# A change to a kernel

A Trainium2 kernel in Tile. Each change is traced through the code before it is run; then its result is given, and at the end why.

## The inputs

From the reference program:

~~~python
D_MODEL = 1024
BATCH = 1
SEQ = 1024
DEPTH = 2
DEC_BATCH = 8
DEC_SEQ = 4
PAST_LEN = 8192
PAGE_SIZE = 128
N_MIXERS = 2
GLA_HEADS = 4
GLA_DK = D_MODEL // 2
GLA_DV = D_MODEL
GLA_DK_HEAD = GLA_DK // GLA_HEADS
GLA_DV_HEAD = GLA_DV // GLA_HEADS
GLA_GATE_RANK = 16
GLA_TAU = 16.0
GLA_CHUNK = 64
GLA_IN = 2 * GLA_DK + 2 * GLA_DV + GLA_GATE_RANK
CONV_WIDTH = 3
D_FF = 4 * D_MODEL
N_GLA = (DEPTH + 1) // 2
N_CONV = DEPTH // 2
ALPHA = (2 * DEPTH) ** 0.25
BETA = (8 * DEPTH) ** -0.25
LN_EPS = 1e-5
RMS_EPS = 1e-6
kernel_name = "gla_shortconv_hybrid_step"
_drawn_inputs = setup_inputs
def setup_inputs(seed: int = 0) -> dict:
    key = jax.random.key(seed)
    ks = jax.random.split(key, 20)
    nrm = jax.random.normal
    f32 = jnp.float32
    return {
        "x_prompt": nrm(ks[0], (BATCH, SEQ, D_MODEL), f32),
        "x_sample": nrm(ks[1], (DEC_BATCH, DEC_SEQ, D_MODEL), f32),
        "state_gla": 0.5 * nrm(ks[2], (N_GLA, DEC_BATCH, GLA_HEADS, GLA_DK_HEAD, GLA_DV_HEAD), f32),
        "state_conv": nrm(ks[3], (N_CONV, DEC_BATCH, CONV_WIDTH - 1, D_MODEL), f32),
        "gla_w_in": nrm(ks[4], (N_GLA, D_MODEL, GLA_IN), f32) * D_MODEL ** -0.5,
        "gla_w_gate_up": nrm(ks[5], (N_GLA, GLA_GATE_RANK, GLA_DK), f32) * GLA_GATE_RANK ** -0.5,
        "gla_b_gate": 0.1 * nrm(ks[6], (N_GLA, GLA_DK), f32),
        "gla_norm_g": 1.0 + 0.01 * nrm(ks[7], (N_GLA, GLA_HEADS, GLA_DV_HEAD), f32),
        "gla_w_o": nrm(ks[8], (N_GLA, GLA_DV, D_MODEL), f32) * (GLA_DV ** -0.5 * BETA),
        "conv_w_in": nrm(ks[9], (N_CONV, D_MODEL, 3 * D_MODEL), f32) * D_MODEL ** -0.5,
        "conv_w_conv": nrm(ks[10], (N_CONV, CONV_WIDTH, D_MODEL), f32) * CONV_WIDTH ** -0.5,
        "conv_w_out": nrm(ks[11], (N_CONV, D_MODEL, D_MODEL), f32) * (D_MODEL ** -0.5 * BETA),
        "mlp_w_up": nrm(ks[12], (DEPTH, D_MODEL, D_FF), f32) * D_MODEL ** -0.5,
        "mlp_w_down": nrm(ks[13], (DEPTH, D_FF, D_MODEL), f32) * (D_FF ** -0.5 * BETA),
        "ln1_g": 1.0 + 0.01 * nrm(ks[14], (DEPTH, D_MODEL), f32),
        "ln1_b": 0.01 * nrm(ks[15], (DEPTH, D_MODEL), f32),
        "ln2_g": 1.0 + 0.01 * nrm(ks[16], (DEPTH, D_MODEL), f32),
        "ln2_b": 0.01 * nrm(ks[17], (DEPTH, D_MODEL), f32),
    }
def setup_inputs(seed=0):
    import zlib
    import numpy as np
    out = dict(_drawn_inputs(seed))
    spreads = {}
    factors = {'gla_norm_g': 25.161, 'ln1_g': 3.602, 'ln1_b': 3.472, 'ln2_g': 3.824, 'ln2_b': 10.027}
    for name, (base, spread) in spreads.items():
        noise = np.random.default_rng([zlib.crc32(name.encode()), seed]).standard_normal(out[name].shape)
        drawn = base * np.exp(spread * noise) if base else spread * noise
        out[name] = __import__('jax').numpy.asarray(drawn.astype(out[name].dtype))
    for name, factor in factors.items():
        out[name] = (out[name] * factor).astype(out[name].dtype)
    return out
~~~

## The kernel

This version passes the check below. Parts that the changes do not touch are left out, as marked.

~~~python
import math
from contextlib import ExitStack
import concourse.bass as bass
import concourse.tile as tile
from concourse import mybir
from concourse.masks import make_identity
from concourse._compat import with_exitstack
F32 = mybir.dt.float32
F32R = mybir.dt.float32r
U8 = mybir.dt.uint8
AF = mybir.ActivationFunctionType
ALU = mybir.AluOpType
PSUM = bass.MemoryType.PSUM
P = 128
D = 1024
KC = D // P
# ... lines 17 to 20 left out
NTOK = SEQ + NS
TGS = [(0, 384), (384, 384), (768, 288)]
TT = [(t * P, P) for t in range(8)] + [(SEQ, NS)]
H = 4
DK = 128
DV = 256
# ... lines 27 to 29 left out
DFF = 4096
ALPHA = 4 ** 0.25
LN_EPS = 1e-5
RMS_EPS = 1e-6
RINGW = 384
NRING = 8
KB = 1
PE_GHZ = 2.24
WARM = 8
D_VAR, D_RSTD, D_FIN = 6000, 500, 1000
NW = 4
# ... lines 41 to 46 stand in the diff
UP = (1, 2, 5, 6, 3, 7, 4)
DOWN = (7, 1, 6, 4, 2, 5, 3)
def f32(ap):
    return ap.bitcast(F32)
@with_exitstack
def hybrid_step(ctx, tc, x_prompt, x_sample, state_gla, state_conv, gla_w_in, gla_w_gate_up, gla_b_gate,
                gla_norm_g, gla_w_o, conv_w_in, conv_w_conv, conv_w_out, mlp_w_up, mlp_w_down,
                ln1_g, ln1_b, ln2_g, ln2_b,
                y_prompt, y_sample, gla_p, gla_s, conv_p, conv_s):
    nc = tc.nc
    V, A, G, PE = nc.vector, nc.scalar, nc.gpsimd, nc.tensor
    count = [0]
    const = ctx.enter_context(tc.tile_pool(name="const", bufs=1))
# ... lines 60 to 66 stand in the diff
    small = glac.enter_context(tc.tile_pool(name="small", bufs=2))
    def nm(s):
        count[0] += 1
        return f"{s}{count[0]}"
    def ps():
        return psp.tile([P, 512], F32, tag="ps", name=nm("ps"))
    def ring():
        return ringp.tile([P, RINGW], F32, tag="ring", name=nm("ring"))
    def raw():
        return rawp.tile([P, D], F32, tag="raw", name=nm("raw"))
    identity = const.tile([P, 144], F32, name="identity")
    ident = identity[:, :P]
    cbuf = const.tile([P, 384], F32, name="cbuf")
    make_identity(nc, ident)
    eps = const.tile([P, 2], F32, name="eps")
    epst = {e: eps[:, i:i + 1] for i, e in enumerate((LN_EPS, RMS_EPS))}
# ... lines 83 to 88 left out
    XH = [gx.tile([P, KC, n], F32R, name=f"XH{i}") for i, (_, n) in enumerate(TGS)]
    XL = [gx.tile([P, KC, n], F32R, name=f"XL{i}") for i, (_, n) in enumerate(TGS)]
    xs = gx.tile([P, KC, NS], F32, name="xs")
    zflat = zp.tile([P, KC * NTOK], F32, name="Z")
    Z = zflat.rearrange("p (k n) -> p k n", n=NTOK)
    ACC = [Z[:, :, t0:t0 + n] for t0, n in TGS]
    gconst = glac.enter_context(tc.tile_pool(name="gconst", bufs=1))
# ... lines 96 to 109 left out
    V.tensor_tensor(mask_sf.rearrange("p (s l) -> p s l", l=LSEQ),
                    mask_f[:NS, :NS].rearrange("p (s l) -> p s l", l=LSEQ),
                    blk.unsqueeze(2).to_broadcast([NS, NSEQ, LSEQ]), op=ALU.mult)
# ... lines 113 to 139 left out
    def add(src, shape, centered=False):
        units.append((src, shape, centered))
    for h in range(H):
        for base in (0, 512):
            add(wi[:, :, base + h * DK:base + (h + 1) * DK], [KC, P])
        for half in range(2):
            add(wi[:, half * 4:half * 4 + 4, 1024 + h * DV:1024 + (h + 1) * DV], [4, DV])
        for m in range(2):
            c0 = 2048 + h * DV + m * P
            add(wi[:, :, c0:c0 + P], [KC, P])
        for m in range(2):
            r0 = h * DV + m * P
            add(gla_w_o[0, r0:r0 + P, :], [KC, P], True)
# ... lines 153 to 155 left out
    def issue():
        if issued[0] >= len(units):
            return
        src, shape, centered = units[issued[0]]
        r = raw()
        rv = r.rearrange("p (a b) -> p a b", b=shape[1])
        if len(src.shape) == 2:
            src = src.rearrange("p (a b) -> p a b", b=shape[1])
        nc.sync.dma_start(rv, src)
        if shape == [4, DV]:
            raw_v.append(rv)
        hi = wp.tile([P, D], F32R, tag="whi", name=nm("whi"))
        lo = wp.tile([P, D], F32R, tag="wlo", name=nm("wlo"))
        if centered:
            mean = small.tile([P, 1], F32, tag="wmean", name=nm("wmean"))
            A.activation(hi, r, AF.Identity, accum_out=mean)
            V.tensor_scalar(mean, mean, -1.0 / D, None, op0=ALU.mult)
            A.activation(hi, r, AF.Identity, bias=mean)
            V.scalar_tensor_tensor(lo, r, mean, f32(hi), op0=ALU.add, op1=ALU.subtract)
        else:
            A.copy(hi, r)
            V.tensor_sub(lo, r, f32(hi))
        issued[0] += 1
        ready.append((hi.rearrange("p (a b) -> p a b", b=shape[1]), lo.rearrange("p (a b) -> p a b", b=shape[1])))
    def take():
        return ready.pop(0)
    clock = [0.0]
    later = []
    def cost(n, passes):
        clock[0] += passes * (n / PE_GHZ + 3.0)
    def after(key, *steps):
        later.append([clock[0] + steps[0][0], key, list(steps)])
    def run_one(chain):
        chain[2].pop(0)[1]()
        if chain[2]:
            chain[0] = clock[0] + chain[2][0][0]
        else:
            later.remove(chain)
    def tick():
        for chain in list(later):
            while chain[2] and chain[0] <= clock[0]:
                run_one(chain)
    def need(key):
        for chain in list(later):
            while chain[1] == key and chain[2]:
                run_one(chain)
    def mm(out, w, x, start=True, stop=True):
        PE.matmul(out, w, x, start=start, stop=stop)
        cost(out.shape[-1], 4)
    def mm3(out, wh, wl, xh, xl, first, last):
        PE.matmul(out, wh, xh, start=first, stop=False)
        PE.matmul(out, wh, xl, start=False, stop=False)
        PE.matmul(out, wl, xh, start=False, stop=last)
        cost(out.shape[-1], 3)
    def proj(unit, tg):
        wh, wl = unit
        n = TGS[tg][1]
        need(("x", tg))
        acc = ps()
        for k in range(KC):
            mm3(acc[:, :n], wh[:, k, :], wl[:, k, :], XH[tg][:, k, :], XL[tg][:, k, :], k == 0, k == KC - 1)
        tick()
        return acc
    def accumulate(us, hs, tg, first=False, last=None):
        n = TGS[tg][1]
        z = ACC[tg]
        while last is not None and tg in waiting:
            need(("centered", waiting[0]))
        sums = [None, None]
        nl = normed(tg) if last is not None else 0
        for m in range(KC):
# ... lines 227 to 234 stand in the diff
                V.tensor_add(z[:, m, :], z[:, m, :], acc[:, :n])
            if nl:
                sq = ring()
                A.activation(sq[:, :nl], z[:, m, :nl], AF.Square)
                e = 0 if m in (5, 7) else 1
                if sums[e] is None:
                    sums[e] = sq
                else:
                    (V, G)[e].tensor_add(sums[e][:, :nl], sums[e][:, :nl], sq[:, :nl])
            tick()
        if nl:
            layer_norm(tg, sums, *last)
    def normed(tg):
        return max(0, min(TGS[tg][1], TH - TGS[tg][0]))
    table = [None]
    def explog():
        if table[0] != "explog":
            tc.keep_in_program_order(A.preload_act_table_set("natural_log_exp_and_others"))
            table[0] = "explog"
    def rstd_of(var_ps, n, eps, scale=1.0, out=None):
        y = ring()
        explog()
        A.activation(y[:, :n], var_ps[:, :n], AF.Ln, scale=scale, bias=epst[eps])
        v = ring()
        V.tensor_scalar(v[:, :n], var_ps[:, :n], scale, eps, op0=ALU.mult, op1=ALU.add)
        A.activation(y[:, :n], y[:, :n], AF.Exp, scale=-0.5)
        t = ring()
        V.tensor_mul(t[:, :n], y[:, :n], y[:, :n])
        V.scalar_tensor_tensor(t[:, :n], t[:, :n], -0.5, v[:, :n], op0=ALU.mult, op1=ALU.mult)
        out = y if out is None else out
        V.scalar_tensor_tensor(out[:, :n], t[:, :n], 1.5, y[:, :n], op0=ALU.add, op1=ALU.mult)
        return out
    def mean_over(src, n):
        hi = ringp.tile([P, RINGW], F32R, tag="ring", name=nm("ring"))
        lo = ringp.tile([P, RINGW], F32R, tag="ring", name=nm("ring"))
        V.tensor_copy(hi[:, :n], src[:, :n])
        V.tensor_sub(lo[:, :n], src[:, :n], f32(hi[:, :n]))
        def product():
            out = ps()
            PE.matmul(out[:, :n], ones_r, hi[:, :n], start=True, stop=False)
            PE.matmul(out[:, :n], ones_r, lo[:, :n], start=False, stop=True)
            cost(n, 2)
            return out
        return product
    def layer_norm(tg, sums, pg, pb):
        n = normed(tg)
        z = ACC[tg][:, :, :n]
        box = {}
        def split():
            V.tensor_add(sums[0][:, :n], sums[0][:, :n], sums[1][:, :n])
            box["mean"] = mean_over(sums[0], n)
        def var():
# ... lines 287 to 303 stand in the diff
        if len(waiting) == 1:
            center_next()
    def center_next():
        tg = waiting[0]
        n = TGS[tg][1]
        z = ACC[tg]
        box = {}
        def total():
            need(("x", tg))
            s = box["s"] = cbuf
            G.tensor_add(s[:, :n], z[:, 0, :], z[:, 1, :])
            for k in range(2, KC):
                G.tensor_add(s[:, :n], s[:, :n], z[:, k, :])
        def split():
            box["mean"] = mean_over(box["s"], n)
        def mean():
            box["mu"] = box["mean"]()
        def less(k):
            pair = z[:, k:k + 2, :]
            V.tensor_tensor(pair, pair, box["mu"][:, :n].unsqueeze(1).to_broadcast([P, 2, n]), op=ALU.subtract)
        def done():
            waiting.pop(0)
            if waiting:
                center_next()
        after(("centered", tg), (1000, total), (9000, split), (1500, mean), (500, lambda: less(0)),
              *[(1000, lambda k=k: less(k)) for k in range(2, KC, 2)], (0, done))
    staged = []
    def load_x(t):
# ... lines 332 to 335 left out
        else:
            xr = raw()
            nc.sync.dma_start(xr[:tn, :], x_sample.rearrange("s l d -> (s l) d"))
        staged.append(xr)
    def transpose_x(t):
        t0, tn = TT[t]
        tg, off = t // 3, (t % 3) * P
        for kk in range(0, KC, 4):
            pt = ps().rearrange("p (k t) -> p k t", t=P)
            for k in range(4):
                PE.transpose(pt[:, k, :tn], staged[t][:tn, (kk + k) * P:(kk + k + 1) * P], ident[:tn, :tn])
            hi = XH[tg][:, kk:kk + 4, off:off + tn]
            A.copy(hi, pt[:, :, :tn])
            V.tensor_sub(XL[tg][:, kk:kk + 4, off:off + tn], pt[:, :, :tn], f32(hi))
    start = ctx.enter_context(ExitStack())
    start.enter_context(tc.manual_schedule(engines={mybir.EngineType.PE, mybir.EngineType.Activation,
                                                    mybir.EngineType.DVE}))
    wgl = ring()[:, :KC * RANK].rearrange("p (k r) -> p k r", r=RANK)
    idle = ps()
    for _ in range(WARM):
        PE.matmul(idle[:, :P], ones_d, ones_d, start=True, stop=True)
# ... lines 357 to 368 left out
    pqk = [proj(uqk[0], 0)]
    for t in range(3, 6):
        transpose_x(t)
    wg2 = ringp.tile([P, RINGW], F32R, tag="ring", name="wg2")[:, :KC * 2 * RANK].rearrange("p (k r) -> p k r", k=KC)
    V.tensor_copy(wg2[:, :, 0:RANK], wgl)
    V.tensor_sub(wg2[:, :, RANK:], wgl, f32(wg2[:, :, 0:RANK]))
    pqk.append(proj(uqk[1], 0))
    for t in range(6, 9):
        transpose_x(t)
    par_rows = raw()
# ... lines 379 to 385 left out
    col = {}
# ... lines 387 to 392 left out
        col[name] = row
        row += r
    par = const.tile([P, row], F32, name="par")
# ... lines 396 to 399 left out
    with tc.tile_pool(name="gp", bufs=3) as gp:
        def gt(tag, shape, bufs=3, dt=F32):
# ... lines 402 to 404 left out
        def low_rank(tg):
            n = TGS[tg][1]
            pg = ps()
# ... lines 408 to 412 left out
            V.tensor_sub(gl[tg][32:64, :], pg[:32, :n], f32(gl[tg][0:32, :]))
            A.copy(gl[tg][64:96, :], f32(gl[tg][0:32, :]))
        def gate(h, tg):
            n = TGS[tg][1]
            zp = ps()
            PE.matmul(zp[:, :n], w_gate[:, h * DK:(h + 1) * DK], gl[tg], start=True, stop=True)
            cost(n, 1)
            bias = par[:, col["b_gate"] + h:col["b_gate"] + h + 1]
            a = ring()
            explog()
            A.activation(a[:, :n], zp[:, :n], AF.Abs, bias=bias)
            mn = ring()
            V.tensor_scalar(mn[:, :n], zp[:, :n], bias, 0.0, op0=ALU.add, op1=ALU.min)
            A.activation(a[:, :n], a[:, :n], AF.Exp, scale=-1.0)
            A.activation(a[:, :n], a[:, :n], AF.Ln, bias=1.0)
            V.tensor_sub(mn[:, :n], mn[:, :n], a[:, :n])
            b = gt("b", [P, 384])
            for s0, s1, c in segments(tg):
                r0 = 0 if c == CH else 384
                V.tensor_tensor_scan(b[:, s0:s1], reset[:, r0:r0 + s1 - s0], mn[:, s0:s1], 0.0, op0=ALU.mult,
                                     op1=ALU.add)
            return b
        def queries_keys(h, tg, b, uq, uk, dec):
            n = TGS[tg][1]
            pq = pqk.pop(0) if pqk else proj(uq, tg)
            eb = ring()
            explog()
            A.activation(eb[:, :n], b[:, :n], AF.Exp, scale=1.0 / TAU)
            enb = ring()
            A.activation(enb[:, :n], b[:, :n], AF.Exp, scale=-1.0 / TAU)
            ekl = ring()
            last = gt("last", [P, 6], 2)
            d0 = tg * 6
            for s0, s1, c in segments(tg):
# ... lines 447 to 451 left out
                if c == CH:
                    ends = last[:, 0:nch]
                    V.tensor_copy(ends, b3[:, :, c - 1])
                    e2 = ends.rearrange("p (t c) -> p t c", c=2)
                    V.tensor_tensor(e2[:, :, 0], e2[:, :, 0], e2[:, :, 1], op=ALU.add)
                V.tensor_tensor(ekl[:, s0:s1].rearrange("p (c t) -> p c t", t=c),
                                ends.unsqueeze(2).to_broadcast([P, nch, c]), b3, op=ALU.subtract)
            A.activation(ekl[:, :n], ekl[:, :n], AF.Exp, scale=1.0 / TAU)
            q_ = gt("g", [P, 384], 9)
            V.scalar_tensor_tensor(q_[:, :n], pq[:, :n], DK ** -0.5, eb[:, :n], op0=ALU.mult, op1=ALU.mult)
            pk = pqk.pop(0) if pqk else proj(uk, tg)
# ... lines 463 to 472 left out
            V.tensor_tensor(qx[:, :nt * P].rearrange("p (c t) -> p c t", t=CH),
                            q_[:, :nt * P].rearrange("p (c t) -> p c t", t=CH),
                            fac[:, :2 * nt].unsqueeze(2).to_broadcast([P, 2 * nt, CH]), op=ALU.mult)
            return q_, k_, kk_, qx
        def rms(h, tg, o):
            n = TGS[tg][1]
# ... lines 479 to 482 left out
                A.activation(box["b"][:, :n], o[:, 1, :n], AF.Square)
                (V if tg == 2 else G).tensor_add(box["a"][:, :n], box["a"][:, :n], box["b"][:, :n])
            def split():
                box["mean"] = mean_over(box["a"], n)
            def var():
                box["var"] = box["mean"]()
            def norm():
                rstd = rstd_of(box["var"], n, RMS_EPS, D // DV)
                for m in range(2):
                    ncol = col["norm_g"] + h * 2 + m
# ... lines 493 to 501 stand in the diff
            sr = ring()
            A.activation(sr[:, :n], pr[:, :n], AF.Silu)
# ... lines 504 to 510 stand in the diff
        def core(h, qkk, uv, dec, o):
            state = {"S": None}
            dec2 = gt("dec2", [P, 8], 2)
            d3 = dec[:, 0:16].rearrange("p (t c) -> p t c", c=2)
            V.tensor_tensor(dec2, d3[:, :, 0], d3[:, :, 1], op=ALU.mult)
            def early(t):
                tg, off, tn = t // 3, (t % 3) * P, TT[t][1]
                sl = slice(off, off + tn)
                q_, k_, kk_, qx = qkk[tg]
                pk2 = ps()
                if t < 8:
                    PE.transpose(pk2[:, :P], kk_[:, sl], ident)
# ... lines 523 to 525 left out
                else:
                    kk4 = ring()[:, :P]
                    V.tensor_copy(kk4.rearrange("p (g t) -> p g t", g=4),
                                  kk_[:, sl].unsqueeze(1).to_broadcast([P, 4, NS]))
                    PE.transpose(pk2[:, :P], kk4, ident)
                    k2t = ring()[:, :2 * P]
                    for j in range(2):
                        V.tensor_scalar(k2t[:, j * P:(j + 1) * P], pk2[:, :P], seq[:, j:j + 1], None, op0=ALU.mult)
                psc = ps()
                mm(psc[:tn, :tn], k_[:, sl], q_[:, sl])
                if t < 8:
                    st = sT[t % 2]
                    V.copy_predicated(st, mask_p, psc[:, :P])
                    px = ps()
                    mm(px[:, :CH], k_[:, sl], qx[:, off + CH:off + P])
                    A.copy(st[0:CH, CH:P], px[:CH, :CH])
# ... lines 542 to 545 left out
            def sample_values():
                pv = ps()
                for half in range(2):
                    w = raw_v.pop(0)
                    for g in range(4):
                        PE.matmul(pv[g * NS:(g + 1) * NS, :DV], xs[:, half * 4 + g, :], w[:, g, :], start=half == 0,
                                  stop=half == 1)
                cost(DV, 8)
                v4 = gt("v4", [P, DV], 1)
                A.copy(v4, pv[:, :DV])
                return v4
            def values(t):
                tg, off, tn = t // 3, (t % 3) * P, TT[t][1]
                sl = slice(off, off + tn)
                pv = ps()
                if t == 8:
                    mm(pv[:NS, :DV], rep4, v4)
                else:
                    for k in range(KC):
                        wh, wl = uv[k // 4]
                        mm3(pv[:tn, :DV], XH[tg][:, k, sl], XL[tg][:, k, sl], wh[:, k % 4, :], wl[:, k % 4, :], k == 0,
                            k == KC - 1)
                vt = gt("vt", [P, DV], 2)
                if t == 8:
                    for g in range(4):
                        (V.tensor_copy, A.copy)[g % 2](vt[g * NS:(g + 1) * NS, :], pv[:NS, :DV])
                else:
                    A.copy(vt[:tn, :], pv[:tn, :DV])
                tick()
                return vt
            def chunks(t, k2t, st, vt):
                tg, off = t // 3, (t % 3) * P
                qx = qkk[tg][3]
                pkv = ps()
# ... lines 580 to 584 left out
                po = [ps(), ps()]
                for m in range(2):
                    mm(po[m][:, :P], vt[:, m * P:(m + 1) * P], st, stop=S is None)
                    if S is not None:
# ... lines 589 to 597 left out
            def sample(k2t, st, vt):
# ... lines 599 to 612 left out
                def outputs():
                    x = box.pop()
                    po = ps()
                    for m in range(2):
                        ms = slice(m * P, (m + 1) * P)
# ... lines 618 to 621 left out
                    after(("states",), (STEP, products), *[(STEP, lambda j=j: state(j)) for j in range(2)])
                def products():
                    box.extend(ps() for _ in range(4))
# ... lines 625 to 628 left out
                def state(j):
                    for g in range(4):
                        S = s0[j][:, g, :]
                        V.scalar_tensor_tensor(S, S, dec[:, 16 + 4 * j + g:17 + 4 * j + g],
                                               box[g][:, j * DV:(j + 1) * DV], op0=ALU.mult, op1=ALU.add)
                    nc.gpsimd.dma_start(gla_s[0, 4 * j:4 * j + 4, h].rearrange("s p v -> p s v"), s0[j])
                after(("sample",), (0, inter), (2000, outputs))
# ... lines 636 to 641 left out
            for t in range(9):
                if t == 5:
                    for half in range(2):
                        s0.append(raw().rearrange("p (s v) -> p s v", v=DV))
# ... lines 646 to 662 left out
        for tg in range(3):
            low_rank(tg)
        bs = [gate(0, tg) for tg in range(2)]
        start.close()
        held = None
        edge = ctx.enter_context(ExitStack())
        for h in range(H):
# ... lines 670 to 672 left out
            for tg in range(3):
                qkk.append(queries_keys(h, tg, bs[tg], uq, uk, dec))
                if tg == 0 and held is not None:
                    held()
                if (h, tg) == (0, 1):
                    bs.append(gate(0, 2))
            if h == 0:
# ... lines 680 to 682 left out
                for tg, (t0, n) in enumerate(TGS):
                    for k in range(KC):
                        G.tensor_add(ACC[tg][:, k, :], f32(XH[tg][:, k, :]), f32(XL[tg][:, k, :]))
# ... lines 686 to 691 left out
            ur = [take(), take()]
            uo = [take(), take()]
            last = h == H - 1
            hs = []
            def out(tg, hs=hs, uo=uo, h=h, last=last):
                accumulate(uo, hs[tg], tg, first=h == 0, last=(col["ln1g"], col["ln1b"]) if last else None)
                if tg == 2:
                    issue()
                    issue()
            for tg in range(3):
# ... lines 702 to 707 stand in the diff
                    issue()
                if not last:
                    if tg > 0:
                        out(tg - 1)
# ... lines 712 to 730 stand in the diff
    z2 = work.tile([P, KC * NTOK], F32, name="Z2")
    Z2 = z2.rearrange("p (k n) -> p k n", n=NTOK)
    SB = work.tile([P, NB, 512], F32, name="SB")
    cst = cbuf[:, 0:KC * 16].rearrange("p (j s) -> p j s", s=16)
    cnew = cbuf[:, KC * 16:KC * 34].rearrange("p (j s) -> p j s", s=18)
    HQ = {}
    def quads(p_, *qs):
        for q in qs:
            HQ[q] = [p_.tile([P, TH], F32, name=nm(f"H{q}_")) for s in range(NB)]
    quads(hp, 11, 22)
    quads(htop, 21, 12)
# ... lines 742 to 757 stand in the diff
        w = src.shape[-1]
        A.copy(hi[:, :w], src)
        V.tensor_sub(lo[:, :w], src, f32(hi[:, :w]))
        return hi, lo
    def load(queue, dst, src, **kw):
        if len(src.shape) == 3:
            dst = dst.rearrange("p (a b) -> p a b", b=src.shape[2])
        queue.dma_start(dst, src, **kw)
    def tq(t, i, j, k):
        return t[:, i * 4 + k, j * TH:(j + 1) * TH]
    def product(out, wh, wl, bh, bl, first, last, tiles=(0, 1), at=0, nt=NT, parts=(0, 1, 2)):
        for i, (w, b) in ((i, ((wh, bh), (wh, bl), (wl, bh))[i]) for i in parts):
            for n in tiles:
                c = at + n * 512
                PE.matmul(out[:, c:c + nt], w, b[:, n * nt:(n + 1) * nt], start=first and i == 0,
                          stop=last and i == parts[-1])
                cost(nt, 1)
    class Unit:
        def __init__(self, quad, plan, slot, *where, own=None):
            kind, self.blocks, self.leads = plan
            self.quad, self.slot, self.where = quad, slot, where or ("w", 3)
            self.sums = kind != "raw"
# ... lines 780 to 784 left out
            self.issued, self.parts, self.dst = 0, None, own
        def ready(self):
            return self.behind is None or self.behind.parts is not None
        def issue(self):
            i, b = self.issued, self.blocks[self.issued]
            self.issued += 1
            if self.dst is None:
                self.dst = SB[:, self.slot, :] if self.sums else wt()
            if b == "SB":
                self.reads.issue_all()
            src = SB[:, self.slot, :] if b == "SB" else self.quad(b)
            if i == 0 and self.fresh:
                load(nc.sync, self.dst, src)
            else:
                load(nc.gpsimd, self.dst, src, accum_op=ALU.add)
        def issue_all(self):
            while self.issued < len(self.blocks):
                self.issue()
        def split(self):
            self.issue_all()
# ... lines 805 to 810 stand in the diff
        s, v, y, t = (room[:, i, :] for i in range(4))
        box = {}
        def square(k):
            if k == 0:
                V.memset(t[:, 0:P], 1.0 / D)
                A.activation(s, z[:, 0, :], AF.Square)
            else:
                sq = tt()
                A.activation(sq, z[:, k, :], AF.Square)
                V.tensor_add(s, s, sq)
        def var():
            pv = box["var"] = ps2()
            for n in range(2):
                mm(pv[:, n * 512:n * 512 + NT], t[:, 0:P], s[:, n * NT:(n + 1) * NT])
        def rstd_():
            p = cols(box["var"])
            V.tensor_scalar(two(v), p, LN_EPS, None, op0=ALU.add)
            A.activation(two(y), p, AF.Ln, bias=epst[LN_EPS])
            A.activation(y, y, AF.Exp, scale=-0.5)
            V.tensor_mul(t, y, y)
            V.scalar_tensor_tensor(t, t, -0.5, v, op0=ALU.mult, op1=ALU.mult)
            V.scalar_tensor_tensor(y, t, 1.5, y, op0=ALU.add, op1=ALU.mult)
        def finish(zk, k, *rs):
            for c, r in rs:
                V.tensor_mul(zk[:, c], zk[:, c], r)
            g, b = (par[:, col[c] + k:col[c] + k + 1] for c in ("ln1g", "ln1b"))
            if k % 2:
                A.activation(zk, zk, AF.Identity, scale=g, bias=b)
            else:
                V.tensor_scalar(zk, zk, g, b, op0=ALU.mult, op1=ALU.add)
        def first(k):
            finish(Z[:, k, 0:TH], k, (slice(0, 384), cbuf), (slice(384, TH), identity))
            if k == KC - 1:
                make_identity(nc, ident)
        def second(k):
            finish(z[:, k, :], k, (slice(0, TH), y))
        after(("x", 1), *[(100, lambda k=k: first(k)) for k in range(4, KC)])
        after(("x", 2), (3000, lambda: square(0)), *[(100 * (k % 2), lambda k=k: square(k)) for k in range(1, KC)],
              (100, var), (100, rstd_),
              *[(100 * (k not in (3, 5)), lambda k=k: second(k)) for k in range(KC)])
    in_sb = {}
    ONE, TWO, SUM, ON1, ON2 = (11000,), (15000, 9000), (21000, 14000), (12000,), (17000, 9000)
    WUP = {1: ("raw", (11,), ONE), 2: ("raw", (12,), ONE), 5: ("sum", (21, 22), SUM), 6: ("on", (11,), ON1),
           3: ("on", (12,), ON1), 7: ("sum", (11, 21), SUM), 4: ("raw", (22,), ONE)}
    WDOWN = {7: ("raw", (11, 21), TWO), 1: ("raw", (11,), ONE), 6: ("raw", (11, "SB"), TWO), 4: ("raw", (22,), ONE),
             2: ("raw", (12,), ONE), 5: ("on", (), ()), 3: ("on", (11, 12), ON2)}
    EARLY = ("sum", (21, 22), SUM)
    OWN = ("raw", ("SB", 11, 12), (64000, 54000, 48000))
    steps = []
    def step(prep, work_, done, n=0, units=()):
        steps.append((prep, work_, done, n * 122, units))
    def hook(fn):
        step(None, None, fn)
    def up(x, pairs, relu):
        def blocks(prod, box):
            if prod == 1:
                return [split(tq(x, 0, 0, k), TH, "b", 5) for k in range(4)]
            if prod == 2:
                return [split(tq(x, 1, 0, k), TH, "b", 5) for k in range(4)]
            if prod == 3:
                return [split(tq(x, 1, 1, k), TH, "b", 5) for k in range(4)]
            out = []
            for k in range(4):
# ... lines 874 to 888 left out
                out.append(split(t, TH, "b", 5))
            return out
        def done(prod, s, acc):
            h11, h12, h21, h22 = (two(HQ[q][s]) for q in (11, 12, 21, 22))
            p = cols(acc)
            def final(h, sign):
                if relu:
                    A.activation(h, h, AF.Relu, scale=sign)
                    A.activation(h, h, AF.Square)
            if prod == 1:
                A.copy(h11, p)
                A.copy(h21, p)
            elif prod == 2:
                V.tensor_add(h11, h11, p)
                final(h11, 1.0)
            elif prod == 5:
                A.copy(h12, p)
                A.copy(h22, p)
            elif prod == 6:
                V.tensor_sub(h21, h21, p)
                V.tensor_add(h12, h12, h21)
            elif prod == 3:
                V.tensor_add(h12, h12, p)
                final(h12, 1.0)
            elif prod == 7:
                V.tensor_add(h21, h21, p)
                V.tensor_add(h22, h22, h21)
                final(h22, -1.0)
            else:
                V.tensor_add(h21, h21, p)
                if relu:
                    V.scalar_tensor_tensor(h21, h21, 0.0, h21, op0=ALU.min, op1=ALU.mult)
        box = {}
        for prod in UP:
            for i, (s, quad) in enumerate(pairs):
# ... lines 924 to 931 stand in the diff
                            need(("x", 1))
                        if prod == 5:
                            need(("ln", 1))
                            need(("x", 2))
                        box["b"] = blocks(prod, box)
                    b2["b"] = box["b"]
                def work_(b2=b2, early=(prod, i) == (1, 0)):
                    acc = b2["acc"] = ps2()
                    wh, wl = b2["w"]
                    for parts in ((0,), (2,), (1,)) if early else ((0, 1, 2),):
                        for k in range(4):
                            bh, bl = b2["b"][k]
                            product(acc, wh[:, k * P:(k + 1) * P], wl[:, k * P:(k + 1) * P], bh, bl, k == 0,
                                    k == 3 and 1 in parts, parts=parts)
                step(prep, work_, lambda prod=prod, s=s, b2=b2: done(prod, s, b2["acc"]), 24, (u,))
            if prod in hooks:
                hook(hooks.pop(prod))
    hooks = {}
    def down(z, pairs, last, final=False):
        def block(prod, s, part=slice(0, TH)):
            h11, h12, h21, h22 = (HQ[q][s] for q in (11, 12, 21, 22))
            src = {7: h12, 1: h11, 6: h11, 4: h12, 2: h21, 5: h11, 3: h22}[prod]
            if prod == 7:
                V.tensor_sub(h12, h22, h12)
            elif prod == 6:
                V.tensor_add(h11, h11, h12)
            elif prod == 4:
                V.tensor_sub(h12, h11, h21)
            out = split(src[:, part], TH, "b", 5)
# ... lines 961 to 963 left out
        def done(prod, m, acc):
# ... lines 965 to 973 left out
            elif prod == 1:
                A.copy(r, p)
                V.tensor_add(z11, z11, p)
            elif prod == 6:
# ... lines 978 to 981 left out
            elif prod == 4:
                V.tensor_sub(z21, z21, p)
            elif prod == 2:
                V.tensor_add(z11, z11, p)
            elif prod == 5:
# ... lines 987 to 990 left out
        parts = ((0, LAST), (LAST, TH)) if final else ((0, NT), (NT, TH))
        def done_part(prod, j, n, acc):
            lo, hi = parts[n]
            p = acc.rearrange("p (a b) -> p a b", b=512)[:, :, 0:hi - lo]
            z12, z22 = (z[:, i * 4 + 2 * j:i * 4 + 2 * j + 2, TH + lo:TH + hi] for i in range(2))
# ... lines 996 to 998 left out
        box = {}
        n = len(pairs)
        groups = [[i] for i in range(n - 2)] + [[n - 2, n - 1]]
        def down_units(prod, g, *where):
            if last and final and prod == 3:
# ... lines 1004 to 1006 left out
        for prod in DOWN[:5] if last else DOWN:
            accs = {}
            for g in groups:
                b2 = {}
# ... lines 1011 to 1022 left out
                def finish(prod=prod, g=g, accs=accs):
                    if n - 1 in g:
                        for m in range(4):
                            done(prod, m, accs[m])
# ... lines 1027 to 1032 left out
        for prod in DOWN[5:]:
            ws = {}
            for t in range(2):
                accs = {}
                for g in groups:
                    b2 = {}
# ... lines 1039 to 1056 left out
                    def finish(prod=prod, t=t, g=g, accs=accs):
                        if n - 1 in g:
                            for j in range(2):
                                done_part(prod, j, t, accs[j])
# ... lines 1061 to 1068 left out
    def rstd(pt, tn, p_):
# ... lines 1070 to 1077 left out
        A.activation(y, y, AF.Exp, scale=-0.5)
        V.tensor_scalar(v, mv[:tn, 1:2], LN_EPS, -0.5, op0=ALU.add, op1=ALU.mult)
        V.tensor_mul(a, y, y)
        V.tensor_scalar(a, a, v, 1.5, op0=ALU.mult, op1=ALU.add)
# ... lines 1082 to 1158 left out
    def conv(x, z):
# ... lines 1160 to 1163 left out
        def taps(row, j, cg, hh, bg, sign):
# ... lines 1165 to 1171 left out
            def add(o, i, k):
# ... lines 1173 to 1220 left out
    def conv_out(z):
        ln = col["ln1g"] + KC, col["ln1b"] + KC
        wbox = []
        for t in range(2):
            for mg in range(2):
                ws = {}
                for n in range(1 + t):
                    accs = {}
                    for k in range(KC):
                        b2, us = {}, []
# ... lines 1231 to 1251 left out
                        def finish(t=t, mg=mg, n=n, k=k, accs=accs):
                            if k < KC - 1:
                                return
                            for i, acc in accs.items():
                                if t == 0:
                                    zi = two(tq(z, mg, 0, i))
                                else:
                                    zi = z[:, mg * 4 + 2 * i:mg * 4 + 2 * i + 2, TH + n * NT:TH + (n + 1) * NT]
                                V.tensor_add(zi, zi, cols(acc))
                        step(prep, work_, finish, 12 if t else 24, us)
                    if (t, mg) == (0, 0):
                        hook(states)
                    elif (t, mg) == (0, 1):
                        hook(lambda: norm(z, 0, (0, 1, 2, 3, 4), *ln))
                    elif (t, mg) == (1, 1):
                        hook(lambda n=n: norm(z, 1, ((0, 1), (2, 3, 4))[n], *ln))
    def states_in():
        pc = ps2()
        for half in range(2):
            r = wt()
            hs = slice(half * 512, half * 512 + 512)
            nc.sync.dma_start(r[:2 * NSEQ, :], state_conv[0].rearrange("s w d -> (s w) d")[:, hs])
            for j in range(4):
                c = (half * 4 + j) * 16
                PE.transpose(pc[:, c:c + 16], r[:16, j * P:(j + 1) * P], ident[:16, :16])
        V.tensor_copy(cst, pc[:, :KC * 16].rearrange("p (j s) -> p j s", s=16))
    def states():
        for half in range(2):
            pc, cout = ps2(), wt()
            for j in range(4):
                PE.transpose(pc[:18, j * P:(j + 1) * P], cnew[:, half * 4 + j, :], ident)
            A.copy(cout[:18, :], pc[:18, 0:512])
            hs = slice(half * 512, half * 512 + 512)
            nc.gpsimd.dma_start(conv_p[0, 0][:, hs], cout[0:2, :])
            nc.gpsimd.dma_start(conv_s[0].rearrange("s w d -> (s w) d")[:, hs], cout[2:18, :])
# ... lines 1287 to 1289 left out
    def ending():
        room = big().rearrange("p a b -> p (a b)")
        end.extend(room[:, i * D:(i + 1) * D] for i in range(2))
        for i, src in enumerate((ln2_g, ln2_b)):
            nc.gpsimd.dma_start(end[i], src[1:2, :].to_broadcast([P, D]))
        rows_later((0, 1, 2, 3), 6000)
    def rows_later(tiles, each):
        for i, t in enumerate(tiles):
            box = []
            after(("end",), (500 + i * each, lambda t=t, box=box: box.extend(rows_out(t))),
                  (9000, lambda box=box: box[0]()), (9000, lambda box=box: box[1]()))
    def rows_out(t):
        t0, tn = ROWS[t]
        pt = turned(Z2, t0, tn)
        mean, r, _ = rstd(pt, tn, work)
# ... lines 1305 to 1310 left out
        for i in range(2):
            cs = slice(i * 512, i * 512 + 512)
            V.scalar_tensor_tensor(yt[:tn, cs], pt[:tn, cs], mean, end[0][:tn, cs], op0=ALU.subtract, op1=ALU.mult)
            if t >= 7:
                V.scalar_tensor_tensor(yt[:tn, cs], yt[:tn, cs], r, end[1][:tn, cs], op0=ALU.mult, op1=ALU.add)
# ... lines 1316 to 1318 left out
        return (lambda: nc.gpsimd.dma_start(yt[:tn, :], end[1][:tn, :], accum_op=ALU.add),
                lambda: store(slice(0, D)))
    last_tokens()
    mlp(0, Z, Z2)
    conv(Z2, Z)
    mlp(1, Z, Z2)
    todo = [prep for prep, *_ in steps if prep is not None]
    at, dmas = 0, []
    for *_, ns, units in steps:
        for u in units:
            dmas += [(at - lead, u) for lead in u.leads]
        at += ns
    dmas.sort(key=lambda d: d[0])
    n_ready = n_run = at = 0
    def queues():
        stack = ExitStack()
# ... lines 1335 to 1340 stand in the diff
                todo[n_ready]()
                n_ready += 1
            for d in [d for d in dmas if d[0] <= at + ns and d[1].ready()]:
                dmas.remove(d)
                if d[1].issued < len(d[1].blocks):
                    d[1].issue()
            work_()
            n_run += 1
        at += ns
        done()
        tick()
        if n_run == NB:
            order_.close()
            edge.close()
            order_ = queues()
    order_.close()
    need(("end",))
# ... lines 1358 to 1364 left out
def kernel(**inputs):
# ... lines 1366 to 1370 left out
    for name in _INS:
        a = _np.ascontiguousarray(inputs[name])
        arrays[f"in_{name}"] = a
        args.append(nc.dram_tensor(f"in_{name}", a.shape, mybir.dt.from_np(a.dtype), kind="ExternalInput").ap())
    for i, (shape, dtype) in enumerate(_OUTS):
        dt = mybir.dt.from_np(_np.dtype(dtype))
        args.append(nc.dram_tensor(f"out_{i}", shape, dt, kind="ExternalOutput").ap())
# ... lines 1378 to 1380 left out
    return tuple(r.results[0][f"out_{i}"] for i in range(len(_OUTS)))
~~~

## The check

Each version is built for the chip and then run in the instruction-level simulator with its race detector on. The run must end, and the outputs must be finite and agree with the reference within bounds. A version can fail by a data race, a semaphore race, a deadlock, NaN or inf, wrong values, a read of memory that it has not written, or a refusal by the build. The simulator fills memory that was never written with NaN and refuses most reads of bytes that still belong to an earlier tile. Tile gives a tile its slot at its first write; tiles of one tag take their slots in the order in which the code first writes them, while other ready work may be reordered; a deadlock over slots is found when the kernel is built. The race detector takes semaphore waits and drains, with what follows from them, as order. Queue order serves between TensorE's matmuls and transposes, except in the row-tile case below; on another engine it does not order a compute instruction's write after an earlier compute instruction's read, whatever the distance. It also counts as data races, when nothing orders them, two engines on one PSUM bank and 32-partition quadrant, reads included; two matmuls from different row tiles of one tiling mode into one bank and quadrant; and two Pool instructions in which different Q7 cores both read or both write the same 16 partitions, the cores being counted from each operand's start partition. A wait on an engine's compute instruction covers its earlier compute instructions. Most reads of SBUF or PSUM bytes last written under another tensor's name are refused, padding included.

## Change 1, to the kernel above

~~~diff
--- before.py
+++ after.py
@@ -41,6 +41,7 @@
 STEP = 800
 NT = 264
 LAST = 272
+FIRST = (0, 1, 2, 3, 4, 5, 6, 7)
 TH = 2 * NT
 NB = 8
 AHEAD = 2
@@ -60,7 +61,8 @@
     zp = ctx.enter_context(tc.tile_pool(name="zp", bufs=1))
     glac = ctx.enter_context(ExitStack())
     gx = glac.enter_context(tc.tile_pool(name="gx", bufs=1))
-    psp = glac.enter_context(tc.tile_pool(name="psp", bufs=8, space=PSUM))
+    banks = ctx.enter_context(ExitStack())
+    psp = banks.enter_context(tc.tile_pool(name="psp", bufs=8, space=PSUM))
     rawp = glac.enter_context(tc.tile_pool(name="rawp", bufs=3))
     wp = glac.enter_context(tc.tile_pool(name="wp", bufs=NW))
     ringp = glac.enter_context(tc.tile_pool(name="ringp", bufs=NRING))
@@ -227,8 +229,6 @@
             acc = ps()
             for i, ((wh, wl), (hh, hl)) in enumerate(zip(us, hs)):
                 mm3(acc[:, :n], wh[:, m, :], wl[:, m, :], hh, hl, i == 0, i == len(us) - 1)
-            if last is not None and (tg, m) == (2, 0):
-                tick()
             if first:
                 V.scalar_tensor_tensor(z[:, m, :], z[:, m, :], ALPHA, acc[:, :n], op0=ALU.mult, op1=ALU.add)
             else:
@@ -287,17 +287,20 @@
             box["var"] = box["mean"]()
         def rstd():
             box["rstd"] = rstd_of(box["var"], n, LN_EPS, out=identity if tg else cbuf)
-        def finish(k):
-            pair = z[:, k:k + 2, :]
-            V.tensor_tensor(pair, pair, box["rstd"][:, :n].unsqueeze(1).to_broadcast([P, 2, n]), op=ALU.mult)
-            for i in (k, k + 1):
-                g, b = par[:, pg + i:pg + i + 1], par[:, pb + i:pb + i + 1]
-                if i == k:
-                    A.activation(z[:, i, :], z[:, i, :], AF.Identity, scale=g, bias=b)
-                else:
-                    V.tensor_scalar(z[:, i, :], z[:, i, :], g, b, op0=ALU.mult, op1=ALU.add)
-        d_var, d_rstd, d_fin = (1500, 100, 0) if tg else (D_VAR - 1500, D_RSTD, D_FIN)
-        after(("x", tg), (1500, split), (d_var, var), (d_rstd, rstd), *[(d_fin, lambda k=k: finish(k)) for k in range(0, 4, 2)])
+        after(("x", tg), (1500, split), (1500 if tg else D_VAR - 1500, var), (D_RSTD, rstd))
+    def normed_pair(tg, k):
+        n = normed(tg)
+        z, y = ACC[tg][:, :, :n], (cbuf, identity)[tg]
+        pair = z[:, k:k + 2, :]
+        def times():
+            V.tensor_tensor(pair, pair, y[:, :n].unsqueeze(1).to_broadcast([P, 2, n]), op=ALU.mult)
+        def affine(E, i):
+            g, b = (par[:, col[c] + i:col[c] + i + 1] for c in ("ln1g", "ln1b"))
+            if E is A:
+                A.activation(z[:, i, :], z[:, i, :], AF.Identity, scale=g, bias=b)
+            else:
+                V.tensor_scalar(z[:, i, :], z[:, i, :], g, b, op0=ALU.mult, op1=ALU.add)
+        return times, lambda: affine(A, k), lambda: affine(V, k + 1)
     waiting = []
     def center(tg):
         waiting.append(tg)
@@ -493,9 +496,9 @@
                     V.scalar_tensor_tensor(o[:, m, :n], o[:, m, :n], par[:, ncol:ncol + 1], rstd[:, :n],
                                            op0=ALU.mult, op1=ALU.mult)
             after(("rms", tg), (300, squares), (1500, split), (1500, var), (500, norm))
-        def gated(tg, m, ur, o):
+        def gated(tg, m, ur, o, pr=None, E=A):
             n = TGS[tg][1]
-            pr = proj(ur, tg)
+            pr = proj(ur, tg) if pr is None else pr
             if tg == 2:
                 need(("sample",))
             need(("rms", tg))
@@ -504,7 +507,7 @@
             table[0] = "silu"
             V.tensor_mul(sr[:, :n], o[:, m, :n], sr[:, :n])
             hh = gt("g", [P, 384], 9, F32R)
-            A.copy(hh[:, :n], sr[:, :n])
+            (A.copy if E is A else V.tensor_copy)(hh[:, :n], sr[:, :n])
             hl = gt("g", [P, 384], 9, F32R)
             V.tensor_sub(hl[:, :n], sr[:, :n], f32(hh[:, :n]))
             return hh[:, :n], hl[:, :n]
@@ -702,6 +705,7 @@
                 if last and tg == 2:
                     out(0)
                     out(1)
+                    break
                 hs.append([gated(tg, m, ur[m], o[tg]) for m in range(2)])
                 if tg == 2:
                     issue()
@@ -712,19 +716,42 @@
                     if tg == 0:
                         bs = []
                     bs.append(gate(h + 1, tg))
-            if last:
-                edge.enter_context(tc.manual_schedule(engines={mybir.EngineType.DVE, mybir.EngineType.Activation}))
-                out(2)
-            else:
+            if not last:
                 held = lambda out=out: out(2)
-    explog()
-    for tg in range(2):
-        need(("x", tg))
-    glac.close()
+        edge.enter_context(tc.manual_schedule(engines={mybir.EngineType.DVE, mybir.EngineType.Activation}))
+        n2 = TGS[2][1]
+        pr = proj(ur[0], 2)
+        need(("x", 0))
+        hs.append([gated(2, 0, ur[0], o[2], pr)])
+        pairs0 = [normed_pair(0, k) for k in (0, 2)]
+        for f in pairs0[0]:
+            f()
+        pr = proj(ur[1], 2)
+        hs[2].append(gated(2, 1, ur[1], o[2], pr, V))
+        for f in pairs0[1][:1]:
+            f()
+        need(("x", 1))
+        accs = [None] * KC
+        parts2 = list(zip(uo, hs[2]))
+        for ms in ((0, 1, 2), *[(m,) for m in range(3, KC)]):
+            for i, ((wh, wl), (hh, hl)) in enumerate(parts2):
+                for m in ms:
+                    if i == 0:
+                        accs[m] = ps()
+                    PE.matmul(accs[m][:, :n2], wh[:, m, :], hh, start=i == 0, stop=False)
+                    PE.matmul(accs[m][:, :n2], wl[:, m, :], hh, start=False, stop=False)
+                    PE.matmul(accs[m][:, :n2], wh[:, m, :], hl, start=False, stop=i == 1)
+                    cost(n2, 3)
+        for f in pairs0[1][1:]:
+            f()
+        def add_out(m):
+            V.tensor_add(ACC[2][:, m, :], ACC[2][:, m, :], accs[m][:, :n2])
+    print("LATER", [(c[1], len(c[2])) for c in later]); glac.close()
     def pool(name, **kw):
         return tc.tile_pool(name=name, bufs=1, reuse_waits="tile", **kw)
+    ops = ctx.enter_context(pool("ops"))
     work = ctx.enter_context(pool("work"))
-    psq = ctx.enter_context(pool("psq", space=PSUM))
+    psq = []
     hp = ctx.enter_context(pool("hp"))
     top = ctx.enter_context(ExitStack())
     htop = top.enter_context(pool("htop"))
@@ -742,16 +769,16 @@
     def two(ap):
         return ap.rearrange("p (a b) -> p a b", b=NT)
     def ps2():
-        return psq.tile([P, 1024], F32, tag="ps2", bufs=4, name=nm("pq"))
+        return psq[0].tile([P, 1024], F32, tag="ps2", bufs=4, name=nm("pq"))
     def cols(ps_):
         return ps_.rearrange("p (a b) -> p a b", b=512)[:, :, 0:NT]
     def wt():
-        return work.tile([P, 512], F32, tag="raw", bufs=6, name=nm("raw"))
+        return ops.tile([P, 512], F32, tag="raw", bufs=6, name=nm("raw"))
     def tt():
         return work.tile([P, TH], F32, tag="tt", bufs=2, name=nm("tt"))
     def big():
         return work.tile([P, 4, TH], F32, tag="big", bufs=1, name=nm("big"))
-    def split(src, n, tag, bufs, p_=work):
+    def split(src, n, tag, bufs, p_=ops):
         p_ = p_[0] if isinstance(p_, list) else p_
         hi = p_.tile([P, n], F32R, tag=tag + "h", bufs=bufs, name=nm(tag + "h"))
         lo = p_.tile([P, n], F32R, tag=tag + "l", bufs=bufs, name=nm(tag + "l"))
@@ -805,6 +832,42 @@
             dst = SB[:, self.slot, :] if self.dst is None else self.dst
             self.parts = split(dst, 512, *self.where)
             return self.parts
+    def border(u):
+        nonlocal given
+        u.issue_all()
+        w = [ops.tile([P, 512], F32R, tag=t, bufs=3, name=nm(t)) for t in ("wh", "wl")]
+        b = [[], []]
+        def high(k):
+            t = ops.tile([P, TH], F32R, tag="bh", bufs=5, name=nm("bh"))
+            A.copy(t, Z[:, k, 0:TH])
+            b[0].append(t)
+        def low(k):
+            t = ops.tile([P, TH], F32R, tag="bl", bufs=5, name=nm("bl"))
+            V.tensor_sub(t, Z[:, k, 0:TH], f32(b[0][k]))
+            b[1].append(t)
+        (times, even, odd), (times2, even2, odd2) = (normed_pair(1, k) for k in (0, 2))
+        A.copy(w[0], u.dst)
+        times()
+        even()
+        high(0)
+        odd()
+        times2()
+        even2()
+        odd2()
+        for m in FIRST[:2]:
+            add_out(m)
+        V.tensor_sub(w[1], u.dst, f32(w[0]))
+        for k in range(1, 4):
+            high(k)
+            low(k - 1)
+        low(3)
+        for m in FIRST[2:]:
+            add_out(m)
+        banks.close()
+        psq.append(ctx.enter_context(pool("psq", space=PSUM)))
+        u.parts = tuple(w)
+        given = list(zip(*b))
+    given = None
     def last_tokens():
         z = Z[:, :, TH:2 * TH]
         room = big()
@@ -924,8 +987,10 @@
                 b2 = {}
                 u = Unit(quad, WUP[prod], s)
                 def prep(prod=prod, i=i, u=u, b2=b2):
-                    b2["w"] = u.split()
-                    if i == 0:
+                    b2["w"] = u.parts or u.split()
+                    if i == 0 and u.parts and given and "b" not in box:
+                        box["b"] = given
+                    elif i == 0:
                         if prod == 1:
                             need(("ln", 0))
                         if prod == 2:
@@ -1335,6 +1400,7 @@
         stack.enter_context(tc.manual_schedule(engines={nc.sync.engine, nc.gpsimd.engine}))
         return stack
     order_ = queues()
+    border(steps[0][4][0])
     for _, work_, done, ns, _ in steps:
         if work_ is not None:
             while n_ready < min(len(todo), n_run + 1 + AHEAD):
~~~

### Trace

1. The hunks, in order.
   - `FIRST`: a tuple 0..7.
   - `psp` (8 PSUM banks) moves from `glac` to the new stack `banks`.
   - `accumulate` loses its early `tick()`.
   - `layer_norm` keeps split, var and rstd. `normed_pair` returns the multiply and affine closures over `cbuf` or `identity`.
   - `gated` takes `pr` and `E`.
   - The last head breaks at tg 2. `proj`, `gated` and the output matmuls for tg 2 are written out, with `accs` on eight `ps()` tiles.
   - The final `explog()` and the `need` loop go, and a print is added.
   - Pool `ops` takes tags `raw`, `wh/wl` and `bh/bl`. `psq` becomes a list filled later.
   - `border(u)` makes the first unit's weights and `given`, four pairs of `bh/bl` tiles.
   - `prep` in `up` uses `u.parts` and `given`.
   - `border(steps[0][4][0])` runs before the step loop.

2. Are the row scales written before `normed_pair` reads them? `out(0)` queues ("x",0) with 1500, 4500 and 500. `out(1)` costs 8·2·3·174, about 8.4 µs, with ticks, and `need(("x", 0))` follows. `cbuf[:, :384]` is therefore written by `rstd` before `pairs0[0]` reads it. For tg 1, normed is 528-384 = 144, which fits the [P,144] `identity`. `need(("x", 1))` comes before border's `times()`, so the writes precede the reads.

3. Is the table right for the later Ln and Exp now that the bare `explog()` is gone? After `out(1)`, `proj(ur[0],2)` adds 24·131.6 = 3158 ns, so its tick runs split. The second proj's tick runs var and sets rstd 500 ns ahead. The second `gated` sets "silu". `need(("x",1))` then calls `rstd_of`, whose `explog()` reloads. The table is the Ln/Exp one afterwards.

4. Can eight banks be held at once? The order is `accs` 0, 1, 2 with both units, then 3 to 7. The two `pr` tiles are released by their Silu reads, and the variance tile by `rstd_of`, all written earlier. `accs[7]` takes the eighth bank. Nothing allocates PSUM before the `add_out` calls in `border`; `psq` is opened only after those eight calls. Each acc gets start on its first matmul and stop on its sixth, one group to a bank. The Trainium skill's PSUM page says a `first_mm` clears only its own 2 KiB bank, so the interleaving of 0, 1 and 2 is sound.

5. Do chains outlive `glac.close()`? The sample chain starts before the tg loop, as far as printed, and two projections plus `out(0)` and `out(1)` give it over 16 µs. The centering of tg 2 was forced by `accumulate` and now rests on ticks. The lines that call `center` are left out, so this stays unsettled.

6. `border` with its unit: the first up unit is prod 1, `("raw", (11,), ONE)`, so `u.dst` is a `wt()` tile loaded by `issue_all`. The later DMA loop tests `issued < len(blocks)` and does not reload. `w[0]` and `w[1]` are [P,512] F32R under tags `wh` and `wl` with 3 buffers, the shape that `Unit.split` makes. `high(0)` follows `even()` on tile 0, `high(1)` follows `odd()`, and tiles 2 and 3 follow `times2`, `even2` and `odd2`. Each `low(k)` reads `b[0][k]`, appended already. `list(zip(*b))` yields four (hi, lo) pairs, the layout that `product` unpacks. The values are right for the first product.

7. How long does `given` live? `given = None` stands once, and `border` sets it once. No printed line clears it. The test in `prep` is:
   `b2["w"] = u.parts or u.split()`
   `if i == 0 and u.parts and given and "b" not in box:`
   `split()` assigns `self.parts`, so `u.parts` is true for every unit by the time it is tested, including units that `border` never saw. Only `"b" not in box` can discriminate.

8. Running `up` by hand. In mlp(0), prod 1, i 0: box is empty, so `box["b"] = given`. At prod 2, i 0, "b" is in box, so `blocks(2, box)` makes four new pairs through `split(..., TH, "b", 5)`. Prods 5, 6, 3, 7 and 4 do likewise. But `box = {}` is local to each call of `up`, and the drivers include `mlp(0, Z, Z2)` and `mlp(1, Z, Z2)`. The body of `mlp` is left out; `UP` with its relu form is the up product of each. In mlp(1), prod 1, i 0, box is fresh, `given` is still the list, and `u.parts` was just set. So `box["b"] = given` again, and the first-product matmuls of mlp(1) read the four `bh` and four `bl` tiles made in `border`.

9. What does that extra reader do to slots? A tile's release depends on all its accessors. `bh` has 5 slots, and `border` fills 4 with tiles whose last reader is now a matmul in mlp(1). One slot remains. Prod 2 of mlp(0) writes four more `bh` tiles. The first takes slot 5. The second needs a slot, and each is held: four until mlp(1), and the fifth until the last pair of prod 2 has multiplied with it.

10. Can the fifth slot free itself first? Each acc of prod 2 sums k = 0..3, so it needs the second tile to finish. `ps2` has 4 buffers, so the fifth pair's k = 0 matmul waits for an earlier acc's `done`, which waits for k = 1. The fifth tile's remaining readers therefore wait on the second tile's write, which waits on a slot. mlp(1)'s matmuls write `ps2` tiles, which take their slots in code order, after those of prod 2. The wait closes on itself. `bl` has the same count.

11. Could it instead end as stale data? If slots were recycled despite the late reader, mlp(1) would read mlp(0)'s input blocks or a foreign tile, which also could not pass. With releases placed after all accessors, the slot cycle comes first, at build.

12. Forecast: the arithmetic at the border looks sound, and the unsettled centering is only possible trouble. The never-cleared `given` is met on every schedule, and it should appear as a deadlock over the `bh`/`bl` slots when the kernel is built.

Verdict before the run: it deadlocks (chance of passing: 6 in 100).

### Result

The version deadlocked.

~~~text
DeadlockException: Deadlock detected!
Tile bh1231_6072 (needed by I-6074, InstTensorCopy from kernel.py::786) is waiting for a slot of tag 'bh' of pool 'ops' (bufs=5); all of that tag's slots are held by bh1183_5784, bh1184_5793, bh1186_5797, bh1188_5801, bh1229_6068.
Tile raw1258_6277 (needed by I-6278, InstDMACopy from kernel.py::792) is waiting for a slot of tag 'raw' of pool 'ops' (bufs=6); all of that tag's slots are held by raw1224_6032, raw1237_6084, raw1242_6120, raw1246_6163, raw1250_6200, raw1254_6237.
If the tiles on a line above must be live at the same time, raise bufs= for their tag or give some of them another tag.
  line 1444, in kernel: with tile.TileContext(nc) as tc:
~~~

## Trying a fix

Step 9 holds: `bh1183`, `bh1184`, `bh1186` and `bh1188` are `border`'s four tiles, `bh1229` took the fifth slot, and `bh1231` waits. The missing clear is step 7's; the `raw1258` wait likely follows. The repair must make `given` single-use, so `prep` copies and empties it.

~~~diff
--- before.py
+++ after.py
@@ -990,5 +990,6 @@
                     b2["w"] = u.parts or u.split()
                     if i == 0 and u.parts and given and "b" not in box:
-                        box["b"] = given
+                        box["b"] = list(given)
+                        given.clear()
                     elif i == 0:
                         if prod == 1:
~~~

The second call of `up` finds `given` empty and calls `blocks(1, box)`, so the last readers of `border`'s tiles are the eight units of the first product. Those free four of five slots for product 2. The copied list keeps the pairs for `work_`. The deadlock may have hidden a wrong value or a race in the new border order or the PSUM handover; the centering of step 5 also remains unprinted. A pass is still the likelier end. Chance of passing: 77 in 100.

The patched version passed the check.

The run confirms that emptying `given` at its first use removes the slot deadlock and that the rest of the change passes with it; the patched version was not run on a chip. It does not test the `raw1258` reading apart from the rest. The patch cures the fault: the later `up` call builds blocks from its own input. It adds no order and gives up no part of the change. The print of `LATER` remains and is harmless.

## Why change 1 failed

The rule is that a slot comes free only after the last of all its tile's accessors, wherever in the program that reader stands. The message does not state it, but lists the tiles that hold the slots. Before the change, `prep` built the first product's blocks through `blocks(prod, box)` in each call of `up`. The fresh `box` kept them within that call, so no reader in a later MLP could hold them.

On a chip. The build stops while the instructions are being ordered, so no program exists and nothing reaches a chip.

The trace in hindsight. The forecast was right, by the true cause. Steps 7 and 8 decided it: `given` outlives its use and `box` is fresh in the second `up` call. Step 9's count holds as well. Step 7 overstates with "Only `"b" not in box` can discriminate": `i == 0` stands in the same test and discriminates too, though it does not tell the two calls apart. Step 8 rested on the left-out body of `mlp`; the held tiles show that `border`'s tiles still had readers to come, but not in which later call of `up` the next reader stands. Step 5 left the centering of tg 2 unsettled on left-out lines; the patched version keeps that code and passes, which settles the doubt for the simulator. Step 11's alternative was not run.

To carry over. When tiles built ahead are handed over through a variable outside a function called more than once, check that a later call cannot take them again, for example because the first taker empties it, and count the tag's slots against tiles held until the last possible reader.
